# A change to a kernel

A Trainium2 kernel in raw Bass. Each change is traced through the code before it is run; then its result is given, and at the end why.

## The inputs

From the reference program:

~~~python
D_MODEL = 2048
BATCH = 1
SEQ = 256
DEPTH = 1
DEC_BATCH = 8
DEC_SEQ = 1
PAST_LEN = 2048
PAGE_SIZE = 128
F32 = jnp.float32
HEAD_DIM = 128
RET_HEADS = D_MODEL // (2 * HEAD_DIM)
NSA_HEADS = D_MODEL // (2 * HEAD_DIM)
NSA_KV_HEADS = 2
RET_W = RET_HEADS * HEAD_DIM
NSA_W = NSA_HEADS * HEAD_DIM
KV_W = NSA_KV_HEADS * HEAD_DIM
MIX_W = RET_W + NSA_W
RET_CHUNK = 128
RET_ROPE_THETA = 10000.0
ROPE_THETA = 500000.0
ROT_DIM = HEAD_DIM // 4
CMP_BLOCK = 64
SEL_TOPK = 16
WINDOW = 512
WIN_Q_BLOCK = 128
SEL_Q_BLOCK = 64
N_GROUPS = 4
EXPERTS_PER_GROUP = 8
N_EXPERTS = N_GROUPS * EXPERTS_PER_GROUP
EXPERT_TOPK = 2
D_EXPERT = 512
MOE_BLOCK = 128
LN_EPS = 1e-5
GN_EPS = 1e-5
NEG = -1e30
DEEPNORM_ALPHA = (2 * DEPTH) ** 0.25
DEEPNORM_BETA = (8 * DEPTH) ** -0.25
SPLITS = (RET_W, RET_W, RET_W, RET_W, NSA_W, KV_W, KV_W, KV_W, KV_W, KV_W, KV_W, NSA_HEADS * 3)
IN_W = sum(SPLITS)
kernel_name = 'retnet_nsa_hymba_hmoe_deepnorm_step'
~~~

The reference program's inputs, by name, type and shape:

~~~text
x_prompt: float32 [1, 256, 2048]
x_sample: float32 [8, 1, 2048]
cache_cmp_k: float32 [1, 160, 128, 2, 128]
cache_cmp_v: float32 [1, 160, 128, 2, 128]
cache_sel_k: float32 [1, 160, 128, 2, 128]
cache_sel_v: float32 [1, 160, 128, 2, 128]
cache_win_k: float32 [1, 8, 512, 2, 128]
cache_win_v: float32 [1, 8, 512, 2, 128]
state_ret: float32 [1, 8, 8, 128, 128]
page_table: int32 [8, 16]
w_in: float32 [1, 2048, 6680]
w_cmp_k: float32 [1, 64, 128]
w_cmp_v: float32 [1, 64, 128]
ret_gn_g: float32 [1, 1024]
w_o: float32 [1, 2048, 2048]
ln1_g: float32 [1, 2048]
ln1_b: float32 [1, 2048]
w_group: float32 [1, 2048, 4]
b_group: float32 [1, 4]
w_expert: float32 [1, 2048, 32]
b_expert: float32 [1, 32]
w_gate: float32 [1, 32, 2048, 512]
w_up: float32 [1, 32, 2048, 512]
w_down: float32 [1, 32, 512, 2048]
ln2_g: float32 [1, 2048]
ln2_b: float32 [1, 2048]
~~~

## The kernel

This version passes the check below. Parts that the changes do not touch are left out, as marked.

~~~python
from contextlib import ExitStack
import numpy as np
import concourse.bass as bass
from concourse import mybir
F32 = mybir.dt.float32
I32 = mybir.dt.int32
ALU = mybir.AluOpType
F32R = mybir.dt.float32r
ACT = mybir.ActivationFunctionType
AX_X = mybir.AxisListType.X
P = 128
D = 2048
KT = D // P
NP_TOK, NS_TOK = 256, 8
T = NP_TOK + NS_TOK
TOK = ((0, 128), (128, 128), (256, 8))
DH = 128
H = 8
KV = 2
# ... lines 20 to 24 left out
CHUNK = 512
PAST, PAGE, CB = 2048, 128, 64
NPAGE = PAST // PAGE
NBLK = PAST // CB
WIN = 512
TOPK = 16
NG, EPG, NE, DE = 4, 8, 32, 512
BS = 64
MAXB = NE + (2 * T - NE) // BS + 1
SCALE = DH ** -0.5
# ... lines 35 to 98 left out
        ("earlier", np.tile((b33[None] < b33[:, None]).reshape(1, -1) * 1.0, (16, 1))),
    ]
    return _layout(prompt), _layout(sample), _layout(router)
class Counter:
    def __init__(self, eng, sem):
        self.eng, self.sem, self.base, self.k, self.i, self.per = eng, sem, 0, 0, None, 0
# ... lines 105 to 111 left out
    def link(self, ins):
        ins.then_inc(self.sem, 1)
        self.k += 1
        self.eng.wait_ge(self.sem, self.value())
class Memory:
    pass
def view(base, first, *dims):
    v = base[:, first:first + int(np.prod(dims))]
    if len(dims) == 1:
        return v
    names = "abcd"[:len(dims)]
    return v.rearrange(f"p ({' '.join(names)}) -> p {' '.join(names)}", **dict(zip(names, dims)))
class Taker:
    def __init__(self, base, first, end):
        self.base, self.at, self.end = base, first, end
    def __call__(self, *dims):
        v = view(self.base, self.at, *dims)
        self.at += int(np.prod(dims))
        assert self.at <= self.end, (self.at, self.end)
        return v
# ... lines 132 to 141 left out
RING, PROJ, XT0 = 0, 20480, 33840
WORK = XT0 + KT * T
# ... lines 144 to 146 left out
END = 52040
KEEP = 700
def phase_a(nc, a, o, m, sem):
    arena, ps, proj, xt, cst = m.arena, m.ps, m.proj, m.xt, m.cst
    ring = view(arena, RING, 8, 4, CHUNK)
    work = Taker(arena, WORK, KVC)
    gath = work(16, KV * DH)
    wsl = work(16, DH)
    sst = work(2, CHUNK)
    w_gl = m.small(KT, NGL)
# ... lines 157 to 162 stand in the diff
    gl_ready = sem("gl_ready")
    acc_free = sem("acc_free")
    s_out = [sem("s_out0"), sem("s_out1")]
    rows_in, rows_ready = sem("rows_in"), sem("rows_ready")
    gathered, gath_free = sem("gathered"), sem("gath_free")
    wsl_in, wsl_free = sem("wsl_in"), sem("wsl_free")
    w_in = a["w_in"].rearrange("(k p) n -> p k n", p=P)
    with nc.Block() as block:
        @block.sync
        def _(sp):
            sp.dma_start(xt, a["x_t"].rearrange("p (k t) -> p k t", k=KT)).then_inc(loaded, 16)
            with sp.Fori(0, 6) as i:
                for j in range(8):
                    sp.wait_ge(w_free, i * 8 + (j + 1))
                    cols = i * 1024 + (j // 4) * 512
                    sp.dma_start(ring[:, j], w_in[:, (j % 4) * 4:(j % 4) * 4 + 4, bass.ds(cols, CHUNK)]
                                 ).then_inc(w_full[j], 16)
            for j in range(4):
                sp.wait_ge(w_free, 48 + j + 1)
                sp.dma_start(ring[:, j], w_in[:, j * 4:j * 4 + 4, 12 * CHUNK:13 * CHUNK]).then_inc(w_full[j], 16)
        @block.tensor
        def _(pe):
            pe.sem_inc(w_free, 8)
            pe.wait_ge(loaded, 16)
            def chunk(u, banks_free, full):
                pe.wait_ge(acc_free, banks_free)
                for j in range(4 * u, 4 * u + 4):
                    pe.wait_ge(w_full[j], full)
# ... lines 191 to 208 left out
        def _(act):
            act.sem_inc(acc_free, 6)
            act.dma_start(cst[:, 0:a["const_p"].shape[1]], a["const_p"]).then_inc(consts_in, 16)
            act.dma_start(w_gl, a["w_gl"].rearrange("p (k n) -> p k n", k=KT)).then_inc(consts_in, 16)
            for t in (0, 1):
                act.dma_start(m.wrep[t * CB:(t + 1) * CB, 0, :], a["w_cmp_k"]).then_inc(consts_in, 16)
                act.dma_start(m.wrep[t * CB:(t + 1) * CB, 1, :], a["w_cmp_v"]).then_inc(consts_in, 16)
            def read_out(u, ready, col, n, sample_to):
# ... lines 217 to 220 left out
                for t in (0, 1):
                    nc.scalar.copy(proj[:, t, col], ps[:, 3 * u + t, 0:n]).then_inc(acc_free, 1)
                nc.scalar.copy(sst[0:NS_TOK, u, 0:n], ps[0:NS_TOK, 3 * u + 2, 0:n]).then_inc(acc_free, 1)
                act.wait_ge(acc_free, 6 + 3 * ready)
                act.dma_start(sample_to, sst[0:NS_TOK, u, 0:n]).then_inc(s_out[u], 16)
# ... lines 226 to 231 left out
            read_out(0, 13, slice(12 * CHUNK, 13 * CHUNK), CHUNK, m.ps_w)
            read_out(1, 14, slice(GL, IN_W), NGL, m.ps_g)
            for u in (0, 1):
                act.wait_ge(s_out[u], 112)
        @block.gpsimd
        def _(pool):
            for g in (0, 1):
# ... lines 239 to 244 stand in the diff
                for quarter in range(4):
                    pool.wait_ge(wsl_free, 4 * kind + quarter + 1)
                    pool.dma_start(wsl, a[("w_cmp_k", "w_cmp_v")[kind]][quarter * 16:quarter * 16 + 16, :]
                                   .unsqueeze(0).broadcast_to([P, 16, DH])).then_inc(wsl_in, 16)
                    for g in (0, 1):
                        n += 1
                        pool.wait_ge(gath_free, n)
                        pool.indirect_dma_start(
                            out=gath.rearrange("p a b -> p (a b)"), out_offset=None,
                            in_=a[("cmp_k", "cmp_v")[kind]],
                            in_offset=bass.IndirectOffsetOnAxis(ap=gather_row[:, 4 * g + quarter:4 * g + quarter + 1], axis=0),
                        ).then_inc(gathered, 16)
# ... lines 257 to 265 stand in the diff
            done.link(v.memset(m.pooled, 0.0))
            n = 0
            for kind in (0, 1):
                for quarter in range(4):
                    v.wait_ge(wsl_in, 16 * (4 * kind + quarter + 1))
                    for g in (0, 1):
                        n += 1
                        v.wait_ge(gathered, 16 * n)
                        x4 = gath.rearrange("p j (k d) -> p j k d", k=KV)
                        done.link(v.tensor_tensor(x4, x4, wsl.unsqueeze(2).broadcast_to([P, 16, KV, DH]), ALU.mult))
                        for w in (8, 4, 2, 1):
                            done.link(v.tensor_tensor(gath[:, 0:w], gath[:, 0:w], gath[:, w:2 * w], ALU.add))
# ... lines 278 to 283 stand in the diff
    c_ = lambda n, r=P: cst[0:r, CP[n][0]:CP[n][0] + CP[n][1]]
    kt = m.small(2, KV, NP_TOK)
    kc4 = m.small(KV, 4)
    vc4 = m.small(KV * DH)
    gates = m.small(2, NGL)
    mean, var = m.small(2, H), m.small(2, H)
    mx, nm, sm, rc = (m.small(2, 3) for _ in range(4))
    k_out = m.small(H, DH)
# ... lines 292 to 300 left out
    cw = view(arena, WORK + 5760, 2, 2, KV * DH)
    n_w = Taker(arena, WORK, WORK + 5760)
    q_stage, q_t = n_w(2, 2, P), n_w(2, P)
    prob = n_w(2, 516)
    prob_t, prob_c = n_w(2, 512), n_w(256)
    zero = n_w(KV * DH)
# ... lines 307 to 313 stand in the diff
        @block.sync
        def _(sp):
            for n, (out, col) in enumerate((("p_ck", CK), ("p_cv", CV), ("p_sk", SK), ("p_sv", SV))):
                if n == 0:
                    sp.wait_ge(S["b_roped"], 3)
                sp.dma_start(o[out].rearrange("a b (t p) k d -> p (a b t) (k d)", p=P), proj[:, :, col:col + KV * DH]
                             ).then_inc(S["b_stored"], 16)
            for out, col in (("p_wk", WK), ("p_wv", WV)):
                rows = o[out].rearrange("a b (t p) k d -> p (a b t) (k d)", p=P)
                sp.dma_start(rows[:, 2:4, :], proj[:, :, col:col + KV * DH]).then_inc(S["b_stored"], 16)
                sp.wait_ge(S["zero_ready"], 1)
                for t in (0, 1):
                    sp.dma_start(rows[:, t, :], zero).then_inc(S["b_stored"], 16)
# ... lines 327 to 332 stand in the diff
            A.activation(gates, proj[:, :, GL:IN_W], ACT.Sigmoid).then_inc(S["b_gates"], 1)
            act.wait_ge(S["b_roped"], 2)
            with act.Fori(0, H) as h:
                act.wait_ge(S["r_t"], h + 1)
                A.copy(stage[:, 0:2, :], proj[:, :, bass.ds(h * DH + RQ, DH)])
                A.copy(stage[:, 2:4, :], proj[:, :, bass.ds(h * DH + RK, DH)]).then_inc(S["r_staged"], 1)
            A.activation(proj[:, :, RG:RG + 1024], proj[:, :, RG:RG + 1024], ACT.Silu).then_inc(S["b_silu"], 1)
            act.dma_start(gn, a["gn_g"].broadcast_to([P, H * DH])).then_inc(S["gn_in"], 16)
            act.wait_ge(S["gn_var"], 1)
            A.activation(var, var, ACT.Sqrt, bias=c_("eps"), scale=1.0 / DH).then_inc(S["gn_std"], 1)
            for br in (0, 1):
                act.wait_ge(S["kt_t"], 1)
                A.copy(kt[:, br], ps[:, 5 + br, :].rearrange("p (k t) -> p k t", k=KV)).then_inc(S["kt_in"], 1)
            act.wait_ge(S["c4_ready"], 1)
            A.copy(kc4, ps[:, 7, 0:8].rearrange("p (k b) -> p k b", k=KV)).then_inc(S["c4_in"], 1)
            A.copy(vc4[0:4, :], ps[0:4, 7, 256:512]).then_inc(S["c4_in"], 1)
# ... lines 349 to 352 left out
            with act.Fori(0, G) as g:
                for kv in range(KV):
                    head = g * DH + (NQ + kv * G * DH)
                    A.copy(q_stage[:, kv], proj[:, :, bass.ds(head, DH)]).then_inc(S["n_staged"], 1)
                    act.wait_ge(S["n_max"], g * 2 + kv + 1)
# ... lines 358 to 362 left out
                    last.then_inc(S["n_exp"], 1)
                    act.wait_ge(S["n_pt"], g * 2 + kv + 1)
                    A.copy(prob_t[:, 0], ps[:, 4, :]).then_inc(S["n_ev"], 1)
                    act.wait_ge(S["n_o"], g * 2 + kv + 1)
                    A.copy(xt[:, bass.ds(g + (H + kv * G), 1), 0:256], ps[:, 7, 0:256].unsqueeze(1)
                           ).then_inc(S["n_out"], 1)
        @block.vector
        def _(v):
# ... lines 371 to 376 left out
            v.sem_inc(S["b_roped"], 1)
            rope(v, done, by_head(RK, H), cr, sr, scratch)
            done.link(v.tensor_scalar(proj[:, :, RK:RV], proj[:, :, RK:RV], RET_SCALE, None, ALU.mult))
            v.sem_inc(S["b_roped"], 1)
            for n, col in ((H, NQ), (KV, CK), (KV, SK), (KV, WK)):
                rope(v, done, by_head(col, n), cn, sn, [s[:, :, 0:n, 0:16] for s in scratch])
            v.sem_inc(S["b_roped"], 1)
# ... lines 384 to 389 left out
            with v.Fori(0, H) as h:
# ... lines 391 to 404 left out
                v.sem_inc(S["r_ev"], 1)
# ... lines 406 to 450 left out
                    v.tensor_scalar(nm, mx, -1.0, None, ALU.mult).then_inc(S["n_max"], 1)
# ... lines 452 to 460 left out
                    v.sem_inc(S["n_prob"], 1)
                    v.wait_ge(S["n_pt"], n)
                    v.tensor_copy(prob_c[0:4, :], ps[0:4, 6, 0:256])
                    v.tensor_copy(prob_t[:, 1], ps[:, 5, :]).then_inc(S["n_ev"], 1)
# ... lines 465 to 467 left out
        def _(pe):
            ident = c_("ident")
# ... lines 470 to 515 left out
            with pe.Fori(0, G) as g:
                for kv in range(KV):
# ... lines 518 to 527 left out
                    pe.wait_ge(S["n_prob"], n)
# ... lines 529 to 532 left out
                    last.then_inc(S["n_pt"], 1)
                    pe.wait_ge(S["n_ev"], n * 2)
# ... lines 535 to 538 left out
                    pe.matmul(ps[:, 7, 0:256], vc4[0:4, kv * DH:(kv + 1) * DH], prob_c[0:4, :],
                              start=False, stop=True).then_inc(S["n_o"], 1)
                    pe.wait_ge(S["n_out"], n)
def phase_s(nc, a, o, m, sem):
    arena, ps, xt, ident = m.arena, m.ps, m.xt, m.cst[:, 0:P]
    (_, CP), (cs, CS), _ = constants()
    w = Taker(arena, PROJ, XT0)
    ct = w(cs.shape[1])
    s_ = lambda n, r=64: ct[0:r, CS[n][0]:CS[n][0] + CS[n][1]]
    rq, rk, rg, nq, gnr, kv5, kvw = (w(DH) for _ in range(7))
    v_new = w(KV * DH)
    gate = w(3)
    rs = [w(64) for _ in range(4)]
# ... lines 552 to 558 stand in the diff
    imp8, score = w(256), w(NBLK + 1)
    selrow = w(NBLK + 1)
    mx, nm, sm, rc = (w(3) for _ in range(4))
    osum, otmp, ot_r = w(DH), w(DH), w(64)
    mean, var = w(1), w(1)
    prob = view(arena, WORK, PAST + 16 + WIN)
    probs, probw = prob[0:64, 0:PAST + 8], prob[0:64, PAST + 8:PAST + 16 + WIN]
    new_cols = prob[0:64, PAST:PAST + 16]
    pt = view(arena, WORK + 2600, 23, 64)
    pown = view(arena, WORK + 4100, 2, 20, 64)
# ... lines 569 to 630 stand in the diff
            pool.wait_ge(S["s_roped_out"], 32)
            for n, out in enumerate(("s_ck", "s_cv", "s_sk", "s_sv")):
# ... lines 633 to 639 stand in the diff
            rows = lambda n: m.ps_a[n].rearrange("s (h d) -> (s h) d", d=DH)
            act.dma_start(ct, a["const_s"]).then_inc(S["s_in"], 16)
            for dst, n in ((rq, 0), (rk, 1), (rg, 3), (nq, 4), (kv5, 5)):
                act.dma_start(dst[0:64, :], rows(n)).then_inc(S["s_in"], 16)
# ... lines 644 to 649 left out
            A.activation(gate[0:64, :], gate[0:64, :], ACT.Sigmoid).then_inc(S["s_gate"], 1)
            A.activation(rg[0:64, :], rg[0:64, :], ACT.Silu).then_inc(S["s_silu"], 1)
            act.wait_ge(S["s_tr"], 1)
            A.copy(tr.rearrange("p a b -> p (a b)")[:, 0:288], ps[:, 0, 0:288]).then_inc(S["s_tr_in"], 1)
            for b in range(NS_TOK):
                act.wait_ge(S["s_st_new"], b + 1)
                act.dma_start(o["s_ret"][0, b].rearrange("h d e -> d h e"), s_new[b % 2]).then_inc(S[f"s_st_out{b % 2}"], 16)
            act.wait_ge(S["s_st_o"], 8)
            A.copy(ot_r, ps[:, 1, 0:64]).then_inc(S["s_otr"], 1)
            act.wait_ge(S["s_or"], 1)
            A.copy(osum[0:64, :], ps[0:64, 2, 0:DH]).then_inc(S["s_or_in"], 1)
# ... lines 661 to 663 left out
            act.wait_ge(S["s_ft"], 1)
            A.copy(xt[:, 0:H, NP_TOK:T], ps[:, 3, 0:64].rearrange("p (s h) -> p h s", h=H)).then_inc(S["s_ftin"], 1)
            act.wait_ge(S["s_kct"], 1)
            A.copy(kct.rearrange("p a b -> p (a b)"), ps[:, 4, :]).then_inc(S["s_kct_in"], 1)
# ... lines 668 to 678 stand in the diff
            act.wait_ge(S["s_pt"], 1)
            A.copy(pt[:, 0:8, :].rearrange("p a b -> p (a b)"), ps[:, 0, :]).then_inc(S["s_pt_in"], 1)
            A.copy(pt[:, 8:16, :].rearrange("p a b -> p (a b)"), ps[:, 1, :]).then_inc(S["s_pt_in"], 1)
            A.copy(pt[:, 16:22, :].rearrange("p a b -> p (a b)"), ps[:, 2, 0:384]).then_inc(S["s_pt_in"], 1)
            A.copy(pt[0:16, 22, :], ps[0:16, 2, 384:448]).then_inc(S["s_pt_in"], 1)
            act.wait_ge(S["s_ot"], 1)
            A.copy(xt[:, H:2 * H, NP_TOK:T], ps[:, 3, 0:64].rearrange("p (s h) -> p h s", h=H)).then_inc(S["s_fin"], 1)
            act.wait_ge(S["s_fin"], 1)
        @block.vector
        def _(v):
# ... lines 689 to 699 left out
            v.sem_inc(S["s_rot"], 1)
            v.wait_ge(S["s_tr_in"], 1)
            gam = s_("gamma", P).unsqueeze(2).broadcast_to([P, H, DH])
            for b in range(NS_TOK):
                v.wait_ge(S[f"s_st_in{b % 2}"], 32 * (b // 2 + 1))
                if b >= 2:
                    v.wait_ge(S["s_st_o"], b - 1)
# ... lines 707 to 709 left out
                v.tensor_tensor(s_new[b % 2], s_old[b % 2], v_rep[b % 2], ALU.add).then_inc(S["s_st_new"], 1)
# ... lines 711 to 716 left out
            last.then_inc(S["s_q"], 1)
# ... lines 718 to 734 left out
            v.tensor_scalar(nm[0:64, 0:1], mx[0:64, 0:1], -1.0, None, ALU.mult).then_inc(S["s_cmax"], 1)
# ... lines 736 to 738 left out
            v.tensor_scalar(prob_c[0:64, :], prob_c[0:64, :], rc[0:64, 0:1], None, ALU.mult).then_inc(S["s_cprob"], 1)
            v.wait_ge(S["s_imp"], 1)
# ... lines 741 to 743 left out
            done.link(v.memset(score[0:16, NBLK - 1:NBLK + 1], -NEG))
            other = score[0:16, :].unsqueeze(1).broadcast_to([16, NBLK + 1, NBLK + 1])
            mine = score[0:16, :].unsqueeze(2).broadcast_to([16, NBLK + 1, NBLK + 1])
            v.tensor_tensor(cmpt[0:16], other, mine, ALU.is_gt)
            done.link(v.tensor_tensor(eqt[0:16], other, mine, ALU.is_equal))
            done.link(v.tensor_tensor(eqt[0:16], eqt[0:16], s_("earlier", 16).rearrange("p (a b) -> p a b", a=NBLK + 1), ALU.mult))
            done.link(v.tensor_tensor(cmpt[0:16], cmpt[0:16], eqt[0:16], ALU.add))
            done.link(v.tensor_reduce(selrow[0:16, :], cmpt[0:16], AX_X, ALU.add))
# ... lines 752 to 762 stand in the diff
            done.link(v.memset(probw[:, 8:9], NEG))
            v.tensor_reduce(mx[0:64, 1:2], probs, AX_X, ALU.max)
            done.link(v.tensor_reduce(mx[0:64, 2:3], probw, AX_X, ALU.max))
            v.tensor_scalar(nm[0:64, 1:3], mx[0:64, 1:3], -1.0, None, ALU.mult).then_inc(S["s_max"], 1)
            v.wait_ge(S["s_exp"], 1)
            v.wait_ge(S["s_gate"], 1)
# ... lines 769 to 773 left out
            v.sem_inc(S["s_prob"], 1)
            v.wait_ge(S["s_pt_in"], 4)
            for b in range(NS_TOK):
                if b >= 2:
                    v.wait_ge(S["s_vst"], b - 1)
                v.tensor_tensor(pown[:, b % 2], pt[:, 0:20, :], s_("own_row", P)[:, 64 * b:64 * b + 64].unsqueeze(1).broadcast_to([P, 20, 64]),
                                ALU.mult).then_inc(S["s_pown"], 1)
            v.wait_ge(S["s_vst"], 8)
            half = s_("half")
            done.link(v.tensor_scalar(r64(osum), ps[0:64, 7, 0:DH], half[:, 0:1], None, ALU.mult))
            v.scalar_tensor_tensor(r64(osum), ps[0:64, 7, DH:2 * DH], half[:, 1:2], r64(osum), ALU.mult, ALU.add
                                   ).then_inc(S["s_half"], 1)
        @block.tensor
        def _(pe):
# ... lines 788 to 791 left out
            pe.transpose(ps[:, 0, 256:288], kvw[0:32, :], ident[0:32, 0:32]).then_inc(S["s_tr"], 1)
            pe.wait_ge(S["s_tr_in"], 1)
            for b in range(NS_TOK):
# ... lines 795 to 798 left out
                last.then_inc(S["s_st_o"], 1)
            pe.wait_ge(S["s_otr"], 1)
            pe.transpose(ps[0:64, 2, 0:DH], ot_r, ident).then_inc(S["s_or"], 1)
# ... lines 802 to 808 left out
            pe.wait_ge(S["s_q"], 1)
            for dst, keys in ((slice(0, 256), [kct[:, kv, :] for kv in range(KV)]),
                              (slice(256, 264), [tr[:, 3, :].rearrange("p (s x) -> p x s", x=8)[:, 4 + kv, :] for kv in range(KV)]),
                              (slice(264, 272), [tr[:, 4, 0:32].rearrange("p (s x) -> p x s", x=4)[:, kv, :] for kv in range(KV)])):
                for kv in range(KV):
                    last = pe.matmul(ps[0:64, 5, dst], q_kv[:, kv, :], keys[kv], start=(kv == 0), stop=(kv == 1))
            last.then_inc(S["s_c"], 1)
            pe.wait_ge(S["s_cprob"], 1)
            pe.matmul(ps[0:16, 6, 0:256], s_("to_kv")[0:64, :], prob_c[0:64, :], start=True, stop=True).then_inc(S["s_imp"], 1)
# ... lines 818 to 835 stand in the diff
                    src = probs[:, n * P:(n + 1) * P]
                elif n < 20:
                    src = probw[:, 8 + (n - 16) * P:8 + (n - 15) * P]
                elif n < 22:
                    src = prob_c[0:64, (n - 20) * P:(n - 19) * P]
                else:
                    src = new_cols
                rows = 16 if n == 22 else P
                last = pe.transpose(ps[0:rows, n // 8, (n % 8) * 64:(n % 8) * 64 + 64], src, id64)
            last.then_inc(S["s_pt"], 1)
            pe.wait_ge(S["s_pt_in"], 4)
            for g in (0, 1):
                pe.matmul(ps[0:64, 7, 0:256], pt[:, 20 + g, :], m.pooled[:, 1, g, :], start=(g == 0), stop=False)
            pe.matmul(ps[0:64, 7, 0:256], pt[0:16, 22, :], v_new[0:16, :], start=False, stop=False)
# ... lines 850 to 857 stand in the diff
                last.then_inc(S["s_vst"], 1)
            pe.wait_ge(S["s_half"], 1)
            pe.transpose(ps[:, 3, 0:64], osum[0:64, :], id64).then_inc(S["s_ot"], 1)
def phase_c(nc, a, o, m, sem):
    arena, ps, xt = m.arena, m.ps, m.xt
    _, _, (cr, CR) = constants()
    ring = view(arena, RING, 8, 4, CHUNK)
# ... lines 865 to 876 left out
    el, sel, c8 = sm(3, NG, EPG), sm(3, EPG), sm(3, EPG)
# ... lines 878 to 880 left out
    both, sums = sm(3, NE), sm(2, NE)
# ... lines 882 to 889 left out
    S = {n: sem(n) for n in names.split()}
    w_full = [sem(f"c_wfull{j}") for j in range(8)]
    w_o = a["w_o"].rearrange("(k p) n -> p k n", p=P)
    with nc.Block() as block:
        @block.sync
        def _(sp):
            for i in range(2):
                for j in range(8):
                    if i:
                        sp.wait_ge(S["c_free"], j + 1)
                    cols = i * 1024 + (j // 4) * 512
                    sp.dma_start(ring[:, j], w_o[:, (j % 4) * 4:(j % 4) * 4 + 4, cols:cols + CHUNK]).then_inc(w_full[j], 16)
            sp.wait_ge(S["c_h"], 3)
            for t, (t0, n) in enumerate(TOK):
                sp.dma_start(m.h_d[t0:t0 + n, :], h[0:n, t, :]).then_inc(S["c_hst"], 16)
            sp.wait_ge(S["c_hst"], 48)
        @block.gpsimd
        def _(pool):
            pool.dma_start(tok_id, a["tok_id"]).then_inc(S["c_tmp"], 16)
            pool.memset(zero_i, 0).then_inc(S["c_zero"], 1)
            pool.wait_ge(S["c_zero"], 1)
            pool.dma_start(m.slot_d.rearrange("(s b) o -> s (b o)", s=BS), zero_i[0:BS, :]).then_inc(S["c_zst"], 16)
            pool.wait_ge(S["c_zst"], 16)
            pool.wait_ge(S["c_tmp"], 16)
            pool.wait_ge(S["c_pos"], 1)
            for k in (0, 1):
                for t, (_, n) in enumerate(TOK):
                    pool.indirect_dma_start(out=m.slot_d, out_offset=bass.IndirectOffsetOnAxis(ap=m.pos[0:n, k, t:t + 1], axis=0),
                                            in_=tok_id[0:n, t:t + 1], in_offset=None).then_inc(S["c_scat"], 16)
            pool.wait_ge(S["c_scat"], 96)
            pool.dma_start(m.slot_tok[0:BS, :], m.slot_d.rearrange("(b s) o -> s (b o)", s=BS),
                           allow_slow_non_contiguous=True).then_inc(S["c_slot"], 16)
            pool.wait_ge(S["c_slot"], 16)
# ... lines 923 to 1038 left out
        def _(pe):
# ... lines 1040 to 1052 left out
            ident = r_("ident")
# ... lines 1054 to 1074 left out
def phase_d(nc, a, o, m, sem):
    ps = m.ps
    ident = m.cr[:, 0:P]
    stack = ExitStack()
    def own(name, *dims, dt=F32):
        return stack.enter_context(nc.sbuf_tensor(name, [P, *dims], dt))
# ... lines 1081 to 1091 left out
    S = {n: sem(n) for n in names.split()}
    full = [sem(f"d_full{j}") for j in range(ring)]
# ... lines 1094 to 1096 left out
    with nc.Block() as block:
# ... lines 1098 to 1100 left out
        def _(sp):
            n_blocks = filled(sp)
            with sp.Fori(0, MAXB) as b:
                with sp.If(b < n_blocks):
                    e = sp.value_load(m.btab[0:1, bass.ds(b, 1)], min_val=0, max_val=NE - 1)
                    for j in range(12):
                        sp.wait_ge(S["d_split"], b * 12 + (j + 1))
                        to = raw[:, j % ring]
                        if j < 8:
                            src = (wg, wu)[j % 2][e, :, 4 * (j // 2):4 * (j // 2) + 4, :]
                            sp.dma_start(to.rearrange("p (k f) -> p k f", k=4), src).then_inc(full[j % ring], 16)
                        else:
                            sp.dma_start(to, wd[e, :, j - 8, :]).then_inc(full[j % ring], 16)
        @block.gpsimd
        def _(pool):
            n_blocks = filled(pool)
            def fetch():
                pool.indirect_dma_start(out=xg[0:BS, :], out_offset=None, in_=m.h_d,
                                        in_offset=bass.IndirectOffsetOnAxis(ap=m.cur_tok[0:BS, :], axis=0)).then_inc(S["d_xg"], 16)
            pool.tensor_copy(m.cur_tok[0:BS, :], m.slot_tok[0:BS, 0:1]).then_inc(S["d_xgfree"], 1)
            pool.wait_ge(S["d_xgfree"], 1)
            fetch()
            with pool.Fori(0, MAXB - 1) as b:
                with pool.If(b < n_blocks):
                    pool.wait_ge(S["d_xt"], b + 1)
                    pool.tensor_copy(m.cur_tok[0:BS, :], m.slot_tok[0:BS, bass.ds(b + 1, 1)]).then_inc(S["d_xgfree"], 1)
                    pool.wait_ge(S["d_xgfree"], b + 2)
                    pool.sem_inc(S["d_seen"], 1)
                    fetch()
# ... lines 1130 to 1213 left out
        def _(pe):
# ... lines 1215 to 1224 left out
            with pe.Fori(0, MAXB) as b:
                with pe.If(b < n_blocks):
# ... lines 1227 to 1242 left out
                    pe.sem_inc(S["d_seen"], 1)
# ... lines 1244 to 1251 left out
    arena = m.make_arena()
# ... lines 1253 to 1255 left out
    S.update({n: sem(n) for n in "f_in f_g0 f_g1 f_mv f_std f_o f_st".split()})
    with nc.Block() as block:
        @block.gpsimd
        def _(pool):
            for k, dst in enumerate((y1, y2)):
                for t, (_, n) in enumerate(TOK):
                    pool.indirect_dma_start(out=dst[0:n, t, :], out_offset=None, in_=m.y_d,
                                            in_offset=bass.IndirectOffsetOnAxis(ap=m.pos[0:n, k, t:t + 1], axis=0)).then_inc(S[f"f_g{k}"], 16)
        @block.vector
        def _(v):
            done = m.dve
            v.wait_ge(S["f_in"], 80)
            v.wait_ge(S["f_g0"], 48)
            v.wait_ge(S["f_g1"], 48)
            for t, (_, n) in enumerate(TOK):
                done.link(v.tensor_scalar(h[0:n, t], h[0:n, t], ALPHA, None, ALU.mult))
                for k, yk in enumerate((y1, y2)):
                    done.link(v.scalar_tensor_tensor(h[0:n, t], yk[0:n, t], m.gate_w[0:n, k, t:t + 1], h[0:n, t], ALU.mult, ALU.add))
                for c in range(4):
                    last = v.bn_stats(stats[0:n, t, c, :], h[0:n, t, c * CHUNK:(c + 1) * CHUNK])
                done.link(last)
                v.bn_aggr(agg[0:n, t, :], stats[0:n, t].rearrange("p a b -> p (a b)")).then_inc(S["f_mv"], 1)
            for t, (_, n) in enumerate(TOK):
                v.wait_ge(S["f_std"], t + 1)
                done.link(v.reciprocal(rstd[0:n, t:t + 1], rstd[0:n, t:t + 1]))
                done.link(v.tensor_scalar(h[0:n, t], h[0:n, t], agg[0:n, t, 0:1], rstd[0:n, t:t + 1], ALU.subtract, ALU.mult))
                done.link(v.tensor_tensor(h[0:n, t], h[0:n, t], ln[0:n, 0], ALU.mult))
                v.tensor_tensor(h[0:n, t], h[0:n, t], ln[0:n, 1], ALU.add).then_inc(S["f_o"], 1)
        @block.scalar
        def _(act):
            for n, src in enumerate((a["ln2_g"], a["ln2_b"])):
                act.dma_start(ln[:, n, :], src.broadcast_to([P, D])).then_inc(S["f_in"], 16)
            for t, (t0, n) in enumerate(TOK):
                act.dma_start(h[0:n, t, :], m.h_d[t0:t0 + n, :]).then_inc(S["f_in"], 16)
            for t, (_, n) in enumerate(TOK):
                act.wait_ge(S["f_mv"], t + 1)
                nc.scalar.activation(rstd[0:n, t:t + 1], agg[0:n, t, 1:2], ACT.Sqrt, bias=m.cr[0:n, P:P + 1]).then_inc(S["f_std"], 1)
            for t, (t0, n) in enumerate(TOK):
                act.wait_ge(S["f_o"], t + 1)
                dst = o["y_s"].rearrange("a b d -> (a b) d") if t == 2 else o["y_p"][0, t0:t0 + n, :]
                act.dma_start(dst, h[0:n, t, :]).then_inc(S["f_st"], 16)
            act.wait_ge(S["f_st"], 48)
def trunk(nc, a, o, upto=9):
    with ExitStack() as ctx:
# ... lines 1300 to 1302 left out
        m.make_arena = lambda: ctx.enter_context(nc.sbuf_tensor("arena_f", [P, 26000], F32))
        m.arena = arena_stack.enter_context(nc.sbuf_tensor("arena", [P, END], F32))
        m.ps = ctx.enter_context(nc.psum_tensor("ps", [P, 8, 512], F32))
        def sem(name):
            return ctx.enter_context(nc.semaphore(name))
        def dram(name, shape, dt=F32):
            return nc.dram_tensor(name, shape, dt).ap()
        m.proj = view(m.arena, PROJ, 2, IN_W)
        m.xt = view(m.arena, XT0, KT, T)
        m.pooled = view(m.arena, KVC, 2, 2, KV * DH)
        m.cst = view(m.arena, CONST, 2064)
        m.small = Taker(m.arena, MISC, END)
        m.wrep = m.small(2, DH)
# ... lines 1316 to 1322 stand in the diff
        m.slot_d = dram("slot_token", (MAXB * BS, 1), I32)
        keep = Taker(keep_t, 0, KEEP)
        m.cr = keep(constants()[2][0].shape[1])
        m.slot_tok, m.btab, m.cur_tok = keep(MAXB).bitcast(I32), keep(MAXB + 1).bitcast(I32), keep(1).bitcast(I32)
        m.pos = keep(6).bitcast(I32).rearrange("p (k t) -> p k t", k=2)
        m.gate_w = keep(2, 3)
        m.dve_done, m.act_done = sem("dve_done"), sem("act_done")
# ... lines 1330 to 1345 left out
def host_layout(i):
    f = np.ascontiguousarray
    i = {k: np.asarray(v) for k, v in i.items()}
    (cp, _), (cs, _), (cr, _) = constants()
    x = np.concatenate([i["x_prompt"].reshape(NP_TOK, D), i["x_sample"].reshape(NS_TOK, D)], 0)
    tiles = lambda w: f(w.reshape(KT, P, -1).transpose(1, 0, 2).reshape(P, -1))
    p = np.arange(P)[:, None]
    q = np.arange(4)[None]
# ... lines 1354 to 1365 stand in the diff
        "w_r": tiles(np.concatenate([i["w_group"][0], i["w_expert"][0]], 1)),
        "b_r": np.concatenate([i["b_group"], i["b_expert"]], 1),
        "w_gate": i["w_gate"][0], "w_up": i["w_up"][0], "w_down": i["w_down"][0],
# ... lines 1369 to 1380 left out
~~~

## The check

Each version is built for the chip and then run in the instruction-level simulator with its race detector on. The run must end, and the outputs must be finite and agree with the reference within bounds. A version can fail by a data race, a semaphore race, a deadlock, NaN or inf, wrong values, a read of memory that it has not written, or a refusal by the build. The simulator fills memory that was never written with NaN and refuses most reads of bytes that still belong to an earlier tile. The race detector takes semaphore waits and drains, with what follows from them, as order. Queue order serves between TensorE's matmuls and transposes, except in the row-tile case below; on another engine it does not order a compute instruction's write after an earlier compute instruction's read, whatever the distance. It also counts as data races, when nothing orders them, two engines on one PSUM bank and 32-partition quadrant, reads included; two matmuls from different row tiles of one tiling mode into one bank and quadrant; and two Pool instructions in which different Q7 cores both read or both write the same 16 partitions, the cores being counted from each operand's start partition. A wait on an engine's compute instruction covers its earlier compute instructions. Most reads of SBUF or PSUM bytes last written under another tensor's name are refused, padding included.

## Change 1, to the kernel above

~~~diff
--- before.py
+++ after.py
@@ -157,6 +157,7 @@
     page_of = m.small(2).bitcast(I32)
     half_of = m.small(8).bitcast(I32)
     gather_row = m.small(8).bitcast(I32)
+    eighth = m.small(NS_TOK).bitcast(I32)
     loaded, consts_in = sem("loaded"), sem("consts_in")
     w_full = [sem(f"w_full{j}") for j in range(8)]
     w_free = sem("w_free")
@@ -239,6 +240,10 @@
                 src = a["page_table"][4 * g:4 * g + 4, :].rearrange("s n -> (s n)").unsqueeze(1).unsqueeze(2)
                 pool.dma_start(page_of[:, g:g + 1], src.broadcast_to([64, 2, 1])).then_inc(rows_in, 16)
             pool.dma_start(half_of[:, 0:8], a["half_of"]).then_inc(rows_in, 16)
+            for s in range(NS_TOK):
+                pool.dma_start(m.seq_row[:, s:s + 1], a["page_table"][s].unsqueeze(1).unsqueeze(2).broadcast_to([NPAGE, 8, 1])
+                               ).then_inc(rows_in, 16)
+            pool.dma_start(eighth, a["eighth_of"]).then_inc(rows_in, 16)
             pool.wait_ge(rows_ready, 1)
             n = 0
             for kind in (0, 1):
@@ -257,9 +262,11 @@
         @block.vector
         def _(v):
             done = m.dve = Counter(v, m.dve_done)
-            v.wait_ge(rows_in, 48)
+            v.wait_ge(rows_in, 16 * (4 + NS_TOK))
             pages = page_of.unsqueeze(2).broadcast_to([P, 2, 4])
             done.link(v.tensor_scalar(gather_row.rearrange("p (g q) -> p g q", g=2), pages, 8, None, ALU.mult))
+            done.link(v.tensor_scalar(m.seq_row, m.seq_row, 8, None, ALU.mult))
+            done.link(v.tensor_tensor(m.seq_row, m.seq_row, eighth, ALU.add))
             v.tensor_tensor(gather_row, gather_row, half_of, ALU.add).then_inc(rows_ready, 1)
             v.sem_inc(wsl_free, 1)
             v.sem_inc(gath_free, 1)
@@ -278,6 +285,9 @@
                         done.link(v.tensor_tensor(m.pooled[:, kind, g], m.pooled[:, kind, g], gath[:, 0], ALU.add))
                         v.sem_inc(gath_free, 1)
                     v.sem_inc(wsl_free, 1)
+def fetch_pages(pool, a, m, name, b):
+    return pool.indirect_dma_start(out=m.pages[b % 4].rearrange("p a b -> p (a b)"), out_offset=None, in_=a[name],
+                                   in_offset=bass.IndirectOffsetOnAxis(ap=m.seq_row[:, b:b + 1], axis=0))
 def phase_b(nc, a, o, m, sem):
     arena, ps, proj, xt, cst = m.arena, m.ps, m.proj, m.xt, m.cst
     _, CP = constants()[0]
@@ -307,7 +317,7 @@
     names = (
         "b_roped b_gates b_silu r_staged r_kdec r_t r_qkt r_att r_s r_ev r_o r_done r_done_h gn_in "
         "gn_var gn_std gn_out f_t f_free kt_t kt_in cw_ready c4_ready c4_in n_staged n_t n_qt n_s "
-        "n_max n_exp n_prob n_pt n_ev n_o n_out b_stored zero_ready ")
+        "n_max n_exp n_prob n_pt n_ev n_o n_out b_stored zero_ready k_ahead win_moved ")
     S = {n: sem(n) for n in names.split()}
     V = nc.vector
     with nc.Block() as block:
@@ -327,6 +337,16 @@
             sp.wait_ge(S["r_done"], 1)
             sp.dma_start(o["p_ret"].rearrange("a b h d e -> d (a b h) e"), k_out).then_inc(S["b_stored"], 16)
             sp.wait_ge(S["b_stored"], 16 * 11)
+        @block.gpsimd
+        def _(pool):
+            for b in range(4):
+                fetch_pages(pool, a, m, "sel_k", b).then_inc(S["k_ahead"], 16)
+                pool.dma_start(m.windows[:, b, :], a["win_k"][b].rearrange("(p j) c -> p (j c)", j=4)).then_inc(S["k_ahead"], 16)
+            for out, src in (("s_wk", "win_k"), ("s_wv", "win_v")):
+                rows = o[out].rearrange("a s t k d -> (a s) t (k d)")
+                pool.dma_start(rows[:, 0:WIN - 1, :], a[src][:, 1:WIN, :]).then_inc(S["win_moved"], 16)
+            pool.wait_ge(S["k_ahead"], 128)
+            pool.wait_ge(S["win_moved"], 32)
         @block.scalar
         def _(act):
             A = nc.scalar
@@ -552,7 +572,6 @@
     tr = w(5, 64)
     q_kv = w(KV, 64)
     q_own = w(NS_TOK, KV, 64)
-    q_st = w(4, KV, 64)
     kct = w(KV, KV * P)
     prob_c = w(256)
     sel = w(NBLK + 1)
@@ -569,62 +588,42 @@
     assert 4100 + 2560 <= 7168
     cmpt = view(arena, WORK, NBLK + 1, NBLK + 1)
     eqt = view(arena, WORK + 1100, NBLK + 1, NBLK + 1)
-    st_w = Taker(arena, RING, PROJ)
-    s_old, s_new = [st_w(H, DH) for _ in (0, 1)], [st_w(H, DH) for _ in (0, 1)]
-    v_rep = [st_w(H, DH) for _ in (0, 1)]
-    pages = [view(arena, RING + 4096 * n, NPAGE, KV * DH) for n in range(4)]
-    windows = view(arena, RING + 16384, 4, 2 * WIN)
+    s_old, s_new = [w(H, DH) for _ in (0, 1)], [w(H, DH) for _ in (0, 1)]
+    v_rep = [w(H, DH) for _ in (0, 1)]
+    keys_t = view(arena, WORK + 4100, 4, CHUNK)
+    pages, windows = m.pages, m.windows
     names = (
         "s_in s_rot s_tr s_tr_in s_roped_out s_st_in0 s_st_in1 s_st_new s_st_o s_st_out0 s_st_out1 "
         "s_otr s_or s_or_in s_var s_std s_silu s_gated s_ft s_ftin s_q s_kct s_kct_in s_c s_cexp "
-        "s_cmax s_cprob s_imp s_rank s_selb s_wfull s_kdone s_qst s_max s_exp s_prob s_pt s_pt_in "
-        "s_pown s_half s_ot s_fin s_page_in s_gate s_cpout s_vst ")
+        "s_cmax s_cprob s_imp s_rank s_selb s_turned s_keys0 s_keys1 s_scored s_sel s_max s_exp s_prob s_pt s_pt_in "
+        "s_pown s_half s_ot s_fin s_gate s_cpout s_vst ")
     S = {n: sem(n) for n in names.split()}
     k_full = [sem(f"s_kfull{n}") for n in range(4)]
     v_full = [sem(f"s_vfull{n}") for n in range(4)]
+    kw_full = [sem(f"s_kwfull{n}") for n in range(4)]
+    vw_full = [sem(f"s_vwfull{n}") for n in range(4)]
     with nc.Block() as block:
         @block.sync
         def _(sp):
-            sp.dma_start(m.page_tab[0:1, :], a["page_table"].rearrange("s n -> (s n)").unsqueeze(0)).then_inc(S["s_page_in"], 16)
-            sp.wait_ge(S["s_page_in"], 16)
             for b in range(NS_TOK):
                 if b >= 2:
                     sp.wait_ge(S["s_st_new"], b - 1)
                 sp.dma_start(s_old[b % 2], a["state"][b].rearrange("h d e -> d h e")).then_inc(S[f"s_st_in{b % 2}"], 16)
                 sp.dma_start(v_rep[b % 2].rearrange("p h d -> p (h d)"), m.ps_a[2, b:b + 1, :].broadcast_to([P, H * DH])
                              ).then_inc(S[f"s_st_in{b % 2}"], 16)
-            sp.wait_ge(S["s_st_o"], 8)
+            for b in range(4, NS_TOK):
+                sp.wait_ge(S["s_turned"], 10 * (b - 3))
+                sp.dma_start(windows[:, b % 4, :], a["win_k"][b].rearrange("(p j) c -> p (j c)", j=4)).then_inc(kw_full[b % 4], 16)
+            for b in range(NS_TOK):
+                if b < 4:
+                    sp.wait_ge(S["s_turned"], 10 * (b + 5))
+                else:
+                    sp.wait_ge(S["s_vst"], b - 3)
+                sp.dma_start(windows[:, b % 4, :], a["win_v"][b].rearrange("(p j) c -> p (j c)", j=4)).then_inc(vw_full[b % 4], 16)
             sp.wait_ge(S["s_st_out0"], 64)
             sp.wait_ge(S["s_st_out1"], 64)
-            for full, src, wsrc, used in ((k_full, "sel_kt", "win_kt", "s_kdone"), (v_full, "sel_v", "win_v", "s_vst")):
-                if full is v_full:
-                    sp.wait_ge(S["s_kdone"], 8)
-                for i in range(2):
-                    for u in range(4):
-                        if i:
-                            sp.wait_ge(S[used], u + 1)
-                        with sp.Fori(0, NPAGE) as page:
-                            phys = sp.value_load(m.page_tab[0:1, bass.ds(page + (4 * i + u) * NPAGE, 1)],
-                                                 min_val=0, max_val=a["sel_v"].shape[0] - 1)
-                            if full is k_full:
-                                sp.dma_start(pages[u][:, bass.ds(page, 1), :], a[src][phys].rearrange("d k t -> d (k t)").unsqueeze(1)
-                                             ).then_inc(full[u], 16)
-                            else:
-                                sp.dma_start(pages[u][:, bass.ds(page, 1), :], a[src][phys].unsqueeze(1)).then_inc(full[u], 16)
-                    if i:
-                        sp.wait_ge(S[used], 4)
-                    if full is k_full:
-                        wsrc_v = a[wsrc][4 * i:4 * i + 4].rearrange("s d k t -> d s (k t)")
-                        sp.dma_start(windows, wsrc_v).then_inc(S["s_wfull"], 16)
-                    else:
-                        for u in range(4):
-                            sp.dma_start(windows[:, u, :].rearrange("p (j c) -> p j c", j=4),
-                                         a[wsrc][4 * i + u].rearrange("(j p) c -> p j c", p=P)).then_inc(S["s_wfull"], 16)
         @block.gpsimd
         def _(pool):
-            for out, src in (("s_wk", "win_k"), ("s_wv", "win_v")):
-                rows = o[out].rearrange("a s t k d -> (a s) t (k d)")
-                pool.dma_start(rows[:, 0:WIN - 1, :], a[src][:, 1:WIN, :]).then_inc(S["s_cpout"], 16)
             pool.wait_ge(S["s_rot"], 1)
             pool.dma_start(m.kv5_d.rearrange("s x d -> (s x) d"), kv5[0:64, :]).then_inc(S["s_roped_out"], 16)
             pool.dma_start(m.kvw_d.rearrange("s x d -> (s x) d"), kvw[0:32, :]).then_inc(S["s_roped_out"], 16)
@@ -633,7 +632,16 @@
                 pool.dma_start(o[out].rearrange("a s t k d -> (a s t) k d"), m.kv5_d[:, 2 * n:2 * n + 2, :]).then_inc(S["s_cpout"], 16)
             for n, out in enumerate(("s_wk", "s_wv")):
                 pool.dma_start(o[out][0, :, WIN - 1, :, :], m.kvw_d[:, 2 * n:2 * n + 2, :]).then_inc(S["s_cpout"], 16)
-            pool.wait_ge(S["s_cpout"], 128)
+            for b in range(4, NS_TOK):
+                pool.wait_ge(S["s_turned"], 10 * (b - 3))
+                fetch_pages(pool, a, m, "sel_k", b).then_inc(k_full[b % 4], 16)
+            for b in range(NS_TOK):
+                if b < 4:
+                    pool.wait_ge(S["s_turned"], 10 * (b + 5))
+                else:
+                    pool.wait_ge(S["s_vst"], b - 3)
+                fetch_pages(pool, a, m, "sel_v", b).then_inc(v_full[b % 4], 16)
+            pool.wait_ge(S["s_cpout"], 96)
         @block.scalar
         def _(act):
             A = nc.scalar
@@ -668,11 +676,11 @@
             act.wait_ge(S["s_cmax"], 1)
             A.activation(prob_c[0:64, :], prob_c[0:64, :], ACT.Exp, bias=nm[0:64, 0:1], accum_out=sm[0:64, 0:1]
                          ).then_inc(S["s_cexp"], 1)
-            act.wait_ge(S["s_q"], 1)
-            for b in range(NS_TOK):
-                if b >= 4:
-                    act.wait_ge(S["s_kdone"], b - 3)
-                A.copy(q_st[:, b % 4], q_own[:, b]).then_inc(S["s_qst"], 1)
+            for n in range(5 * NS_TOK):
+                act.wait_ge(S["s_turned"], 2 * n + 1)
+                if n >= 2:
+                    act.wait_ge(S["s_scored"], 2 * n - 3)
+                A.copy(keys_t[:, n % 2], ps[:, 6, :]).then_inc(S["s_keys0"], 1)
             act.wait_ge(S["s_max"], 1)
             A.activation(probs, probs, ACT.Exp, bias=nm[0:64, 1:2], accum_out=sm[0:64, 1:2])
             A.activation(probw, probw, ACT.Exp, bias=nm[0:64, 2:3], accum_out=sm[0:64, 2:3]).then_inc(S["s_exp"], 1)
@@ -752,11 +760,17 @@
             v.tensor_scalar(selrow[0:16, :], selrow[0:16, :], float(TOPK), None, ALU.is_lt).then_inc(S["s_rank"], 1)
             v.wait_ge(S["s_selb"], 1)
             done.link(v.tensor_scalar(sel[0:64, :], ps[0:64, 6, 256:256 + NBLK + 1], 1.0, -NEG, ALU.subtract, ALU.mult))
-            v.wait_ge(S["s_kdone"], 8)
-            for c in range(4):
-                v.scalar_tensor_tensor(probs[:, c * 512:(c + 1) * 512].rearrange("p (b t) -> p b t", t=CB),
-                                       ps[0:64, c, :].rearrange("p (b t) -> p b t", t=CB), SCALE,
-                                       sel[0:64, 8 * c:8 * c + 8].unsqueeze(2).broadcast_to([64, 8, CB]), ALU.mult, ALU.add)
+            v.sem_inc(S["s_sel"], 1)
+            for n in range(5 * NS_TOK):
+                v.wait_ge(S["s_turned"], 2 * n + 2)
+                if n >= 2:
+                    v.wait_ge(S["s_scored"], 2 * n - 2)
+                v.tensor_copy(keys_t[:, 2 + n % 2], ps[:, 7, :]).then_inc(S["s_keys1"], 1)
+            v.wait_ge(S["s_scored"], 10 * NS_TOK)
+            for j in range(NPAGE):
+                by_block = lambda t: t.rearrange("p (b r) -> p b r", r=4)
+                v.scalar_tensor_tensor(by_block(probs[:, j * P:(j + 1) * P]), by_block(ps[0:64, j // 4, j % 4 * P:(j % 4 + 1) * P]), SCALE,
+                                       sel[0:64, 0:NBLK].unsqueeze(2).broadcast_to([64, NBLK, 4]), ALU.mult, ALU.add)
             v.scalar_tensor_tensor(probs[:, PAST:PAST + 8], ps[0:64, 5, 256:264], SCALE, s_("own_add"), ALU.mult, ALU.add)
             v.scalar_tensor_tensor(probw[:, 0:8], ps[0:64, 5, 264:272], SCALE, s_("own_add"), ALU.mult, ALU.add)
             done.link(v.tensor_scalar(probw[:, 8:8 + WIN], ps[0:64, 4, :], SCALE, None, ALU.mult))
@@ -818,18 +832,27 @@
             pe.wait_ge(S["s_rank"], 1)
             pe.matmul(ps[0:64, 6, 256:256 + NBLK + 1], s_("from_kv", 16), selrow[0:16, :], start=True, stop=True).then_inc(S["s_selb"], 1)
             pe.wait_ge(S["s_ftin"], 1)
-            for b in range(NS_TOK):
-                u, i = b % 4, b // 4
-                pe.wait_ge(S["s_qst"], b + 1)
-                pe.wait_ge(k_full[u], 16 * NPAGE * (i + 1))
-                pe.wait_ge(S["s_wfull"], 16 * (i + 1))
-                for kv in range(KV):
-                    for c in range(4):
-                        keys = pages[u][:, 4 * c:4 * c + 4, kv * P:(kv + 1) * P]
-                        pe.matmul(ps[0:64, c, :], q_st[:, u, kv, :], keys, start=(b == 0 and kv == 0), stop=(b == 7 and kv == 1))
-                    last = pe.matmul(ps[0:64, 4, :], q_st[:, u, kv, :], windows[:, u, kv * WIN:(kv + 1) * WIN],
-                                     start=(b == 0 and kv == 0), stop=(b == 7 and kv == 1))
-                last.then_inc(S["s_kdone"], 1)
+            pe.wait_ge(S["s_sel"], 1)
+            def turn(n):
+                b, c, kv = n // 10, n // 2 % 5, n % 2
+                if b >= 4 and c == 0 and kv == 0:
+                    pe.wait_ge(k_full[b % 4], 16)
+                if b >= 4 and c == 4 and kv == 0:
+                    pe.wait_ge(kw_full[b % 4], 16)
+                if n >= 2:
+                    pe.wait_ge(S[f"s_keys{kv}"], n // 2)
+                for j in range(4):
+                    rows = pages[b % 4][:, 4 * c + j, :] if c < 4 else windows[:, b % 4, j * KV * DH:(j + 1) * KV * DH]
+                    last = pe.transpose(ps[:, 6 + kv, j * P:(j + 1) * P], rows[:, kv * DH:(kv + 1) * DH], ident)
+                last.then_inc(S["s_turned"], 1)
+            turn(0)
+            for n in range(10 * NS_TOK):
+                b, c, kv = n // 10, n // 2 % 5, n % 2
+                if n + 1 < 10 * NS_TOK:
+                    turn(n + 1)
+                pe.wait_ge(S[f"s_keys{kv}"], n // 2 + 1)
+                pe.matmul(ps[0:64, c, :], q_own[:, b, kv, :], keys_t[:, 2 * kv + n // 2 % 2], start=(b == 0 and kv == 0),
+                                 stop=(b == 7 and kv == 1)).then_inc(S["s_scored"], 1)
             pe.wait_ge(S["s_prob"], 1)
             for n in range(23):
                 if n < 16:
@@ -850,8 +873,8 @@
             for b in range(NS_TOK):
                 u, i = b % 4, b // 4
                 pe.wait_ge(S["s_pown"], b + 1)
-                pe.wait_ge(v_full[u], 16 * NPAGE * (i + 1))
-                pe.wait_ge(S["s_wfull"], 32 + 64 * (i + 1))
+                pe.wait_ge(v_full[u], 16 * (i + 1))
+                pe.wait_ge(vw_full[u], 16 * (i + 1))
                 for n in range(20):
                     vals = pages[u][:, n, :] if n < 16 else windows[:, u, (n - 16) * 256:(n - 15) * 256]
                     last = pe.matmul(ps[0:64, 7, 0:256], pown[:, b % 2, n, :], vals, start=False, stop=(b == 7 and n == 19))
@@ -1316,7 +1339,9 @@
         m.ps_a = dram("sample_proj", (6, NS_TOK, 1024))
         m.ps_w = dram("sample_proj_w", (NS_TOK, 512))
         m.ps_g = dram("sample_proj_g", (NS_TOK, NGL))
-        m.page_tab = m.small(P).bitcast(I32)
+        m.seq_row = m.small(NS_TOK).bitcast(I32)
+        m.pages = [view(m.arena, RING + 4096 * n, NPAGE, KV * DH) for n in range(4)]
+        m.windows = view(m.arena, RING + 16384, 4, 2 * WIN)
         m.kv5_d = dram("sample_kv", (NS_TOK, 8, DH))
         m.kvw_d = dram("sample_kvw", (NS_TOK, 4, DH))
         m.h_d, m.y_d = dram("h_rows", (T, D)), dram("y_rows", (MAXB * BS, D))
@@ -1354,12 +1379,12 @@
     half = np.tile(4 * (p % 2) + q, (1, 2)).astype(np.int32)
     return {
         "x": x, "tok_id": (np.arange(P)[:, None] + P * np.arange(3)[None]).astype(np.int32), "x_t": tiles(f(x.T)), "const_p": cp, "const_s": cs, "const_r": cr, "half_of": half,
+        "eighth_of": np.tile(p % 8, (1, NS_TOK)).astype(np.int32),
         "page_table": i["page_table"],
         "w_in": i["w_in"][0], "w_gl": tiles(i["w_in"][0][:, GL:]),
         "w_cmp_k": i["w_cmp_k"][0], "w_cmp_v": i["w_cmp_v"][0],
         "cmp_k": i["cache_cmp_k"].reshape(-1, 16 * KV * DH), "cmp_v": i["cache_cmp_v"].reshape(-1, 16 * KV * DH),
-        "sel_kt": f(i["cache_sel_k"][0].transpose(0, 3, 2, 1)), "sel_v": i["cache_sel_v"][0].reshape(-1, PAGE, KV * DH),
-        "win_kt": f(i["cache_win_k"][0].transpose(0, 3, 2, 1)),
+        "sel_k": i["cache_sel_k"].reshape(-1, 16 * KV * DH), "sel_v": i["cache_sel_v"].reshape(-1, 16 * KV * DH),
         "win_k": i["cache_win_k"][0].reshape(NS_TOK, WIN, KV * DH), "win_v": i["cache_win_v"][0].reshape(NS_TOK, WIN, KV * DH),
         "state": i["state_ret"][0], "gn_g": i["ret_gn_g"], "gn_rows": f(np.broadcast_to(i["ret_gn_g"].reshape(1, H, DH), (8, H, DH)).reshape(64, DH)),
         "w_o": i["w_o"][0], "ln1_g": i["ln1_g"], "ln1_b": i["ln1_b"], "ln2_g": i["ln2_g"], "ln2_b": i["ln2_b"],
~~~

### Trace

1. Hunks in order.
 - Phase a: `eighth` in `m.small`; eight page-table DMAs into `m.seq_row`, one into `eighth`; the `rows_in` wait moves from 48 to `16 * (4 + NS_TOK)`; two DVE operations on `seq_row`.
 - `fetch_pages`: indirect gather into `m.pages[b % 4]`.
 - Phase b: semaphores `k_ahead`, `win_moved`; a gpsimd block that prefetches K for b = 0..3 and copies the windows out.
 - Phase s: `q_st` removed; `s_old`, `s_new`, `v_rep` move to the `w` Taker; `keys_t` at WORK+4100; new semaphores; sp and pool streams rewritten.
 - ACT and DVE evacuate banks 6 and 7; masking by page offset; PE turns and scores.
 - Trunk: `page_tab` (128) becomes `seq_row` (8); `m.pages`, `m.windows` over RING. Host: `eighth_of`, `sel_k`, `sel_v`.

2. Row numbers. `rows_in` receives 2 (`page_of`) + 1 (`half_of`) + 8 + 1 = 12 DMAs, 192; the wait is 16·12 = 192. The source `[16, 8, 1]` fills 128 partitions, so partition p gets page p//8. Times 8, plus p%8, gives the row of a table whose rows hold 16 tokens; a 128-token page has 8 rows. Values are small, exact in fp32. Both operations go through `done.link`, and phase b reads `seq_row` only in a later block. This agrees.

3. Layout. Does token order survive the new gather? `pages[b%4][p, n]` is token 16p+n. Turn (c, j) puts `pages[:, 4c+j]` transposed at columns j·128+p, so score bank c, column j·128+p, is token 16p+4c+j. `probs` column n·128+p is therefore token 16p+n, in block (16p+n)//64 = p//4. The V product takes `pt[:, n]` with `pages[u][:, n, :]`, partition p, same token. For windows, `"(p j) c -> p (j c)"` gives token 4p+j; K and V both use it. `memset(probw[:, 8:9], NEG)` hits j=0, p=0, token 0. Shapes and order close.

4. Turn/score handshake. PE runs turn(0), then for each n turn(n+1) and matmul n. Turn n writes bank 6+kv and waits `s_keys{kv}` ≥ n//2. Turn 2 waits `s_keys0` ≥ 1, ACT copy 0; turn 41 waits `s_keys1` ≥ 20, copy 19, which read turn 39; turn 79 waits 39. No PE write meets a reader in its bank.
 ACT trip m waits `s_turned` ≥ 2m+1, which turn 2m meets; DVE waits 2m+2, turn 2m+1. Transposes finish in program order, as the Trainium skill's TensorE page says of MATMULs, so the counts mean what they say.
 Slot reuse: ACT trip m reuses `keys_t[:, m%2]`, last read by matmul 2m-4, count 2m-3, as waited. DVE: matmul 2m-3, count 2m-2, as waited. Matmul n waits `n // 2 + 1` and reads slot `2 * kv + n // 2 % 2`: 0, 2, 1, 3. Matches the writers.

5. Can that loop block itself? Turn 2m comes after matmul 2m-2, so `s_scored` ≥ 2m-1 when ACT trip m needs 2m-3. DVE trip m follows turn 2m+1, with matmul 2m-1 done, and needs 2m-2. PE start needs `s_sel`, which DVE issues before its loop. ACT reaches its loop after `s_cexp`, which leads to `s_cprob`, `s_imp`, `s_rank`, `s_selb`, `s_sel`. No cycle.

6. Bank contents before the loop. Bank 6 holds the importance and selection results. The DVE read of `ps[0:64, 6, 256:...]` is linked before `v.sem_inc(S["s_sel"], 1)`, and PE waits `s_sel`; the increment therefore follows completion, not just dispatch. Bank 7 has no printed reader in this phase before the DVE copies. Bank 5, read after scoring, is not touched by the turns. Scores go to banks 0..4; `start` is set at b=0, kv=0 for each c, once per bank. The transposes use banks 6 and 7, so no `has_written` bit of a score bank is cleared. DVE waits `s_scored` ≥ 80 before reading. The later start in bank 7 follows `s_keys1` ≥ 40, so it is clear of the copies.

7. Slot refills. K for b=4 needs `s_turned` ≥ 10: turns 0..9, including the window chunk c=4 of b=0. For b=7: 40. V for b=0 needs 50, meaning sequence 4 in slot 0 was turned; b=3: 80. V for b=4..7 needs `s_vst` ≥ 1..4, that slot's previous V readers. PE waits `k_full[b % 4]` and `kw_full[b % 4]` at 16, one DMA each, and `v_full`, `vw_full` at 16·(i+1). Turn(40) waits `k_full[0]`; the pool needs only 10 turns for it. On sp the state loads precede, gated by `s_st_new`, which needs none of this. Closed.

8. Prefetch in phase b. `k_ahead` totals 4·32 = 128, `win_moved` 32; both waited at the full total. All increments on each come from pool DMAs. Does something in phase b still use floats 0..20480? The printed views sit at WORK, WORK+5760 and in `proj`, `xt`, `m.small`; lines 292–300 are left out and cannot be judged. The printed ones are disjoint. Phase a's weight ring is finished in its own block. The shifted window copy writes rows 0..WIN-2 and phase s writes row WIN-1; disjoint. `s_cpout` now gets 4+2 DMAs, 96, as waited.

9. Space in `w`: 33840-20480 = 13360 floats. Without `ct`: 896+256+3+256 (`rs`) +320+128+1024+512+256+33+256+33+33+12+320+2 = 4340; plus 3·2048 = 6144 gives 10484. That leaves 2876 for `ct`. Its printed parts include `own_row` 512 and `earlier` 1089; the whole width is left out, but known parts leave over 1200. MISC shrinks by 112 net.

10. WORK overlay. `keys_t` covers WORK+4100..6148, clear of `prob` (to 2576), `pt` (to 4072), `cmpt` and `eqt` (to 2189). It shares with `pown`, written by DVE only after its wait on all 80 scores, hence after every reader and both writers of `keys_t`.

11. Removed waits. The old `s_st_o` and `s_st_out` waits protected RING from the state buffers; those buffers are now in `w`, apart from the pages. `s_st_out` is still waited, at the queue's end. `q_own` is now read directly by PE, which already waits `s_q`, after the DVE writes.

12. Operands. The transposes are fp32 128×128 into fp32 PSUM, four per 2 KiB bank; they overwrite, not accumulate. The masking STT has one PSUM input and one SBUF input. DMAs touch only SBUF and DRAM. Legal.

13. Weighing. No printed line gives a fault. The riskiest access is the refill of pages and windows against PE reads, closed by `s_turned` ≥ 10·(b-3) and 10·(b+5), and by `s_vst` ≥ b-3 for V of b=4..7. Remaining doubt lies in the unseen phase-b views and the width of `ct`. The forecast is that it passes.

Verdict before the run: it passes the check (chance of passing: 80 in 100).

### Result

The version passed the check.

## Why change 1 passed

A near version failed with a data race:

~~~text
PsumBankConflict: PSUM bank conflict (core 0): DVE READ(ps) and the earlier PE WRITE(ps) both use PSUM bank 4, partitions 0-31, and nothing orders them: the earlier instruction is PE instruction #1441 and engine DVE is only synchronized with PE instructions through #1439.
Prior Instruction I-2797 :  PE Matmult wait:S[s_keys1]>=40 out=[dt.float32@ps_set+2048:[[4096, 64], [1, 512]]] in=[dt.float32@arena_set+43700:[[52040, 128], [1, 512]], dt.float32@arena_set+25230:[[52040, 128], [1, 64]]] start_tensor_calc=False stop_tensor_calc=True tile_size=(128, 64) tile_position=(0, 0)  update:S[s_scored]++1
[cut]
~~~

From that version to this one (the hunks that bear on the fault; 3 others are left out):

~~~diff
--- before.py
+++ after.py
@@ -767,5 +767,5 @@
                     v.wait_ge(S["s_scored"], 2 * n - 2)
                 v.tensor_copy(keys_t[:, 2 + n % 2], ps[:, 7, :]).then_inc(S["s_keys1"], 1)
-            v.wait_ge(S["s_kdone"], 8)
+            v.wait_ge(S["s_scored"], 10 * NS_TOK)
             for j in range(NPAGE):
                 by_block = lambda t: t.rearrange("p (b r) -> p b r", r=4)
@@ -852,8 +852,6 @@
                     turn(n + 1)
                 pe.wait_ge(S[f"s_keys{kv}"], n // 2 + 1)
-                last = pe.matmul(ps[0:64, c, :], q_own[:, b, kv, :], keys_t[:, 2 * kv + n // 2 % 2], start=(b == 0 and kv == 0),
+                pe.matmul(ps[0:64, c, :], q_own[:, b, kv, :], keys_t[:, 2 * kv + n // 2 % 2], start=(b == 0 and kv == 0),
                                  stop=(b == 7 and kv == 1)).then_inc(S["s_scored"], 1)
-                if n % 10 == 9:
-                    pe.sem_inc(S["s_kdone"], 1)
             pe.wait_ge(S["s_prob"], 1)
             for n in range(23):
~~~

The weak place is DVE's reads of score banks 0 to 4 (the masking loop reads 0 to 3, the `tensor_scalar` into `probw` reads 4), which must follow the last scoring matmul of each bank. In this version every `pe.matmul(ps[0:64, c, :], ...)` carries `.then_inc(S["s_scored"], 1)`, and DVE waits `v.wait_ge(S["s_scored"], 10 * NS_TOK)`, that is 80, before reading. The count reaches 80 only when trip n = 79 (b = 7, c = 4, kv = 1) has completed.

The near version waited `s_kdone` ≥ 8, raised by a separate `pe.sem_inc(S["s_kdone"], 1)` after trips with `n % 10 == 9`. The Trainium skill's PSUM page gives the deciding rule: a sequencer-only instruction waits for earlier ones to be dispatched, not completed, so a bare `sem_inc` behind the producing instruction, with no wait or drain between, does not show its completion. The message fits: the PE write is I-2797, with `wait:S[s_keys1]>=40`, bank 4 and an `S[s_scored]++1` update, which is trip 79. DVE was synchronized only through PE #1439, while the write is #1441. The semaphore that counted completions was there already; DVE waited on the wrong one. On a chip the same page says such overlap raises `PSUM_COLLISION` and returns wrong data; not run there.

The opposite-looking `v.sem_inc(S["s_sel"], 1)` is safe because the preceding `done.link(...)` waits for its own completion.

The trace in hindsight. The forecast was right. Step 6 decided it with "DVE waits `s_scored` ≥ 80 before reading", and it also asked of `s_sel` whether the increment follows completion. It did not say that the increment rides on the matmul itself. Step 13 ranked the page refills riskiest; the near run failed at the score banks. Steps 8 and 9 left unseen lines open: the phase-b views and the width of `ct`. The pass settles both for the simulator. The message also gives the width: `arena_set+25230` is `q_own[:, 7, 1]`, so `ct` takes 25230 - 960 - 1859 - 20480 = 1931 floats, and `w` needs 10484 + 1931 = 12415 of 13360.

To carry over. When a change hands matmul results in PSUM to another engine, check that the awaited increment is attached to the last matmul and is not a bare `sem_inc` behind it; a bare one is safe only after a wait on that work's completion or a drain.
